# A change to a kernel

A Trainium2 kernel in raw Bass. Each change is traced through the code before it is run; then its result is given, and at the end why.

## The inputs

From the reference program:

~~~python
D_MODEL = 1024
BATCH = 1
SEQ = 256
DEPTH = 2
HEAD_DIM = 64
D_FF = 2816
MACARON_WEIGHT = 0.5
NORM_EPS = 1e-6
QBLK = 128
GATHER_QBLK = 16
NEG_INF = -1e30
FORCE_SCORE = 1e9
REL_BUCKETS = 32
REL_MAX_DIST = 1024
A_SLOT = 0
C_SLOT = 8
D_SLOT = 16
REL_SLOTS = 24
A_HEADS = 8
A_KV_HEADS = 2
A_WINDOW = 128
B_HEADS = 8
MLA_Q_RANK = 256
MLA_KV_RANK = 128
MLA_NOPE = 64
MLA_ROPE = 32
MLA_V = 64
ROPE_THETA = 10000.0
C_HEADS = 8
C_KV_HEADS = 2
CMP_BLOCK = 32
CMP_STRIDE = 16
CMP_HIDDEN = 256
SEL_BLOCK = 64
SEL_TOPK = 8
NSA_WINDOW = 256
D_HEADS = 8
MOBA_BLOCK = 256
MOBA_TOPK = 3
AB_COLS = (A_HEADS * HEAD_DIM, A_KV_HEADS * HEAD_DIM, A_KV_HEADS * HEAD_DIM, MLA_Q_RANK, MLA_KV_RANK, MLA_ROPE)
CD_COLS = (C_HEADS * HEAD_DIM,) + (C_KV_HEADS * HEAD_DIM,) * 6 + (3 * C_HEADS,) + (D_HEADS * HEAD_DIM,) * 3
AB_OUT = A_HEADS * HEAD_DIM + B_HEADS * MLA_V
CD_OUT = C_HEADS * HEAD_DIM + D_HEADS * HEAD_DIM
kernel_name = 'hybrid_swa_mla_nsa_moba_macaron'
def setup_inputs(seed: int = 0) -> dict:
    key = jax.random.key(seed)
    keys = iter(jax.random.split(key, 64))
    def normal(shape, scale):
        return scale * jax.random.normal(next(keys), shape, jnp.float32)
    def dense(fan_in, fan_out):
        return normal((fan_in, fan_out), fan_in ** -0.5)
    def gain(n):
        return 1.0 + normal((n,), 0.05)
    def add_ffn(d, prefix):
        d[prefix + '_pre'] = gain(D_MODEL)
        d[prefix + '_post'] = gain(D_MODEL)
        d[prefix + '_wg'] = dense(D_MODEL, D_FF)
        d[prefix + '_wu'] = dense(D_MODEL, D_FF)
        d[prefix + '_wd'] = dense(D_FF, D_MODEL)
    d = {}
    d['x'] = normal((BATCH, SEQ, D_MODEL), 1.0)
    d['rel_bias_table'] = normal((REL_BUCKETS, REL_SLOTS), 0.3)
    add_ffn(d, 'l0_ffn1')
    d['l0_mix_pre'] = gain(D_MODEL)
    d['l0_mix_post'] = gain(D_MODEL)
    d['l0_w_in'] = dense(D_MODEL, sum(AB_COLS))
    d['l0_sinks'] = normal((A_HEADS,), 0.5)
    d['l0_mla_q_norm'] = gain(MLA_Q_RANK)
    d['l0_mla_w_uq'] = dense(MLA_Q_RANK, B_HEADS * (MLA_NOPE + MLA_ROPE))
    d['l0_mla_kv_norm'] = gain(MLA_KV_RANK)
    d['l0_mla_w_ukv'] = dense(MLA_KV_RANK, B_HEADS * (MLA_NOPE + MLA_V))
    d['l0_w_out'] = dense(AB_OUT, D_MODEL)
    add_ffn(d, 'l0_ffn2')
    add_ffn(d, 'l1_ffn1')
    d['l1_mix_pre'] = gain(D_MODEL)
    d['l1_mix_post'] = gain(D_MODEL)
    d['l1_w_in'] = dense(D_MODEL, sum(CD_COLS))
    d['l1_nsa_pe_k'] = normal((CMP_BLOCK, HEAD_DIM), 0.3)
    d['l1_nsa_pe_v'] = normal((CMP_BLOCK, HEAD_DIM), 0.3)
    d['l1_nsa_wk1'] = dense(CMP_BLOCK * HEAD_DIM, CMP_HIDDEN)
    d['l1_nsa_wk2'] = dense(CMP_HIDDEN, HEAD_DIM)
    d['l1_nsa_wv1'] = dense(CMP_BLOCK * HEAD_DIM, CMP_HIDDEN)
    d['l1_nsa_wv2'] = dense(CMP_HIDDEN, HEAD_DIM)
    d['l1_w_out'] = dense(CD_OUT, D_MODEL)
    add_ffn(d, 'l1_ffn2')
    return d
def setup_inputs(seed=0):
    import zlib
    import numpy as np
    out = dict(_drawn_inputs(seed))
    spreads = {}
    factors = {'l0_sinks': 7.022,
     'l0_ffn2_post': 3.419,
     'l1_ffn1_post': 3.712,
     'l1_nsa_pe_k': 5.097,
     'l1_ffn2_pre': 2.966,
     'l1_ffn2_post': 4.397,
     'l1_mix_post': 3.24}
    for name, (base, spread) in spreads.items():
        noise = np.random.default_rng([zlib.crc32(name.encode()), seed]).standard_normal(out[name].shape)
        drawn = base * np.exp(spread * noise) if base else spread * noise
        out[name] = jnp.asarray(drawn.astype(out[name].dtype))
    for name, factor in factors.items():
        out[name] = (out[name] * factor).astype(out[name].dtype)
    return out
~~~

## The kernel

This version passes the check below. Parts that the changes do not touch are left out, as marked.

~~~python
import math
from contextlib import ExitStack
import numpy as np
import concourse.bass as bass
from concourse import mybir
F32 = mybir.dt.float32
F32R = mybir.dt.float32r
ALU = mybir.AluOpType
ACT = mybir.ActivationFunctionType
AX = mybir.AxisListType.X
P = 128
SEQ = 256
TILES = SEQ // P
D = 1024
KD = D // P
# ... lines 16 to 18 left out
HEAD = 64
HEADS = 8
BUCKETS, SLOTS, MAX_DIST = 32, 24, 1024
MLA_Q, MLA_KV, NOPE, ROPE = 256, 128, 64, 32
MLA_K = NOPE + ROPE
CMP_BLOCK, CMP_STRIDE, CMP_HID = 32, 16, 256
NCMP = (SEQ - CMP_BLOCK) // CMP_STRIDE + 1
CPAD = 16
CROW = 32
FB = 256
FBLOCKS = DFF // FB
FC = FB // P
# ... lines 31 to 47 left out
def trunk(nc, a, out):
# ... lines 49 to 74 left out
    job_base, n = {}, 0
    for name, k in job_counts:
        job_base[name] = n
        n += k
    XT_GROUPS = ((0,), (1, 2), (3, 4), (5, 6, 7))
    TURNS = {name: i for i, name in enumerate(("norm0", "norm1", "out0", "norm2", "norm3", "norm4", "out1", "norm5"))}
# ... lines 81 to 92 left out
    n_ss = n
    OUT = {"w_in0": [4, 8, 10], "up": [12, 17], "w_in1": [21, 23, 29, 31, 33, 35]}
    ATT = {"swa": 0, "mla": 1, "slc": 2, "win": 3, "moba": 4}
# ... lines 96 to 101 stand in the diff
            return ctx.enter_context(nc.sbuf_tensor(name, shape, dt))
        def sem(name):
            return ctx.enter_context(nc.semaphore(name))
        ps = ctx.enter_context(nc.psum_tensor("ps", [P, 8, 512], F32))
# ... lines 106 to 108 left out
        with nc.sbuf_tensor("sel_k", [P, DOWN], F32R) as sel_k:
# ... lines 110 to 123 left out
        bias = sb("bias", [P, 2 * HEADS, SEQ])
        with nc.sbuf_tensor("end_hi", [P, DOWN], F32R) as end_hi, nc.sbuf_tensor("end_lo", [P, DOWN], F32R) as end_lo, \
# ... lines 126 to 131 left out
        causal = sb("causal", [P, SEQ])
# ... lines 133 to 143 left out
        low = sb("low", [P, len(ATT) * UNITS])
        total = sb("total", [P, len(ATT) * UNITS])
        share = sb("share", [P, len(ATT) * UNITS])
        cmp_low = sb("cmp_low", [P, TILES, HEADS])
        cmp_sum = sb("cmp_sum", [P, TILES, HEADS])
# ... lines 149 to 159 left out
        val = heads[:, 10 * SEQ:14 * SEQ].rearrange("p (t c) -> p t c", t=TILES)
# ... lines 161 to 164 left out
        stage = xn
        bias_rows = logit[0:SLOTS, :, :].rearrange("p t c -> p (t c)")[:, 0:ROW]
        attn = raw_down[:, :].rearrange("p (t c) -> p t c", t=TILES)
        latent = val2[:, :, :, :].rearrange("p t a c -> p t (a c)")[:, :, 0:MLA_KV + ROPE]
        stack_q = end_hi[:, :].rearrange("p (s c) -> p s c", s=HEADS)
        stack_k = end_lo[:, 0:4 * SEQ].rearrange("p (low g c) -> p low g c", low=2, g=2)
        mla_qt = bias[:, HEADS:2 * HEADS, :]
        mla_kt = qk
# ... lines 173 to 175 left out
        mix_q = end_hi[:, :].rearrange("p (s c) -> p s c", s=HEADS)
        sel_keys = sel_k[:, :].rearrange("p (low c) -> p low c", low=2)[:, :, 512:1024]\
# ... lines 178 to 185 left out
        def moba_keys(hh):
            _, hi, lo = moba_slots(hh // 4, hh % 2)
# ... lines 188 to 197 left out
        def bias_of_slot(slot, keys):
            first = bias[:, slot, keys - 1:keys]
            return bass.AP(tensor=first.tensor, offset=first.offset, ap=[list(first.ap[0]), [-1, keys]])
        def in_turn(u):
            return ATT["mla"] * UNITS <= u < (ATT["mla"] + 1) * UNITS
# ... lines 203 to 209 stand in the diff
            return ps[:, 3 + u % 3, :] if in_turn(u) else ps[:, own_bank(u), 0:SEQ]
        def copied_by_act(u):
            return u // UNITS != ATT["mla"] and u % HEADS in (0, 2)
        def copied(u):
            mine = copied_by_act(u)
            return (pt_by_act if mine else pt_copied), sum(copied_by_act(v) == mine for v in range(u + 1))
        def prob_slot(u):
            return logit[:, u % 6, :] if u % 6 < 3 else gpost[:, (u % 6 - 3) * SEQ:(u % 6 - 2) * SEQ]
        def probt_slot(u):
            return probt[:, u % 4, :] if u % 4 < 3 else gpost[:, 3 * SEQ:4 * SEQ]
        x_landed = [[sem(f"x_landed{t}_{part}") for part in range(2)] for t in range(TILES)]
        first_landed = [[sem(f"first_landed{n}_{i}") for i in range(len(m))] for n, m in enumerate(FIRST_PIECES)]
# ... lines 222 to 226 left out
        rows_stored, first_bias_landed, bias_landed = sem("rows_stored"), sem("first_bias_landed"), sem("bias_landed")
        main_hi, main_lo = sem("main_hi"), sem("main_lo")
        d_hi, d_lo = sem("d_hi"), sem("d_lo")
# ... lines 230 to 236 left out
        t_ready, t_hi, t_done = sem("t_ready"), sem("t_hi"), sem("t_done")
# ... lines 238 to 241 left out
        proj_ready, proj_out = sem("proj_ready"), sem("proj_out")
# ... lines 243 to 245 left out
        scores_ready, logits_ready, probs_ready = sem("scores_ready"), sem("logits_ready"), sem("probs_ready")
        pt_ready, pt_copied, pt_by_act = sem("pt_ready"), sem("pt_copied"), sem("pt_by_act")
        pv_ready, head_out, share_step = sem("pv_ready"), sem("head_out"), sem("share_step")
# ... lines 249 to 256 left out
        stack_hi, keys_doubled = sem("stack_hi"), sem("keys_doubled")
        mix_hi, mix_doubled, kcmp_hi = sem("mix_hi"), sem("mix_doubled"), sem("kcmp_hi")
        moba_hi, moba_doubled, moba_zeroed = sem("moba_hi"), sem("moba_doubled"), sem("moba_zeroed")
        neg_sinks_ready = sem("neg_sinks_ready")
        cmp_t_ready, cmp_t_done, cmp_o_ready = sem("cmp_t_ready"), sem("cmp_t_done"), sem("cmp_o_ready")
# ... lines 262 to 317 left out
        def spread(ap, shape):
            return ap.unsqueeze(len(ap.shape)).to_broadcast(shape)
        def xt_bank(name, t, k):
# ... lines 321 to 332 stand in the diff
            return ps[0:MLA_K, MLA_BANKS[j], :].rearrange("p (k t) -> p k t", k=2)
        t_banks = []
        for job in range(sum(k for _, k in job_counts)):
            t_banks.append(SPARE_BANKS.get(job, 6 + sum(j not in SPARE_BANKS for j in range(job)) % 2))
# ... lines 337 to 350 left out
        def load_x(queue, t, parts=range(2)):
# ... lines 352 to 354 left out
        def load_bias(queue, first, count, landed):
            src = bass.AP(tensor=rows_dram.tensor, offset=first * ROW, ap=[[1, P], [ROW, count], [1, SEQ]])
            queue.dma_start(bias[:, 0:count, :], src).then_inc(landed, 16)
        @block.sync
        def _(sp):
# ... lines 360 to 443 left out
        def _(pool):
            steps = [0]
            def step(ins):
                steps[0] += 1
                ins.then_inc(const_step, 1)
                pool.wait_ge(const_step, steps[0])
            step(pool.memset(ident[:, :], 0.0))
            step(pool.affine_select(out=ident[:, :], in_=ident[:, :], compare_op=ALU.not_equal, fill=1.0,
                                    base=0, pattern=[[-1, P]], channel_multiplier=1))
# ... lines 453 to 471 left out
            step(pool.affine_select(out=causal[:, P:SEQ], in_=causal[:, P:SEQ], compare_op=ALU.is_ge, fill=BIG,
                                    base=0, pattern=[[-1, P]], channel_multiplier=1))
# ... lines 474 to 591 left out
        def _(act):
# ... lines 593 to 623 left out
            def turned_hi(name, t, gain=None, groups=range(len(XT_GROUPS))):
                base = TURNS[name]
# ... lines 626 to 649 left out
            def y_squares(s_no, t):
                for part in range(2):
# ... lines 652 to 655 left out
                    act.activation(ps[:, ((4, 7), (0, 1))[t][part], :], ps[:, 2 * t + part, :], ACT.Square,
                                   accum_out=sumsq[:, r:r + 1]).then_inc(ss_ready, 1)
# ... lines 658 to 677 left out
            def ffn(u, s_no):
# ... lines 679 to 711 left out
                def step(jc, g, which=(0, 1)):
                    if jc >= 1:
                        behind(jc - 1, g)
                    silu(jc, 0, g)
                    split_main(n0 + jc + 1, g, which)
                    silu(jc, 1, g)
# ... lines 718 to 744 left out
            def project_out(j0, s_no, copies, tiles=range(TILES)):
                for t in tiles:
                    r = rstd_base[f"pre{s_no}"] + t
                    act.wait_ge(rstd_ready, r + 1)
                    act.wait_ge(proj_ready, j0 + t + 1)
                    for dst, src in copies(t):
                        act.activation(dst, src, ACT.Copy, scale=rstd[:, r:r + 1]).then_inc(proj_out, 1)
            def copy(u):
                keys = P * (u % UNITS // HEADS + 1)
                act.wait_ge(pt_ready, u + 1)
# ... lines 755 to 769 stand in the diff
                        copy(u - 2)
                    if u < UNITS and n % HEADS == HEADS - 1:
                        act.wait_ge(sink_added, t + 1)
                        cols = slice(HEADS * t, HEADS * (t + 1))
                        act.activation(sink_exp[:, cols], sink_exp[:, cols], ACT.Exp).then_inc(sink_done, 1)
# ... lines 775 to 777 left out
            j0 = proj_base["w_in0"]
# ... lines 779 to 781 left out
            act.wait_ge(proj_out, OUT["w_in0"][0])
# ... lines 783 to 793 left out
            act.wait_ge(t_ready, job_base["ka"] + 1)
            for g in range(2):
                rows = slice(64 * g, 64 * g + 64)
                act.activation(stack_k[rows, 0, g, :], t_bank(job_base["ka"])[rows, :], ACT.Copy).then_inc(stack_hi, 1)
# ... lines 798 to 802 left out
            def queries_hi(t):
                act.wait_ge(t_ready, job_base["qa"] + t + 1)
                for par in range(2):
                    src, hi, _ = stacked_q(t, par)
                    act.activation(hi, src, ACT.Copy, scale=scale_a).then_inc(stack_hi, 1)
            queries = lambda t: [(stage[:, t, 256:640], ps[:, t, 0:384])]
            project_out(j0 + 4, 1, queries, tiles=(0,))
            load_table(ACT.Exp)
            queries_hi(0)
            project_out(j0 + 4, 1, queries, tiles=(1,))
# ... lines 813 to 818 stand in the diff
                               ACT.Copy, scale=rstd[:, lat + 1:lat + 2]).then_inc(proj_out, 1)
            exps("swa")
            split_main(n0 + 4)
            def latent_kv(t, b, values):
                scale = rstd[:, lat + 2 + t:lat + 3 + t]
                kv = ps[:, 2 + 2 * t + b, :].rearrange("p (h c) -> p h c", h=4)
                if values:
                    act.activation(val[:, t, 256 * b:256 * b + 256].rearrange("p (h c) -> p h c", h=4),
                                   kv[:, :, NOPE:2 * NOPE], ACT.Copy, scale=scale).then_inc(proj_out, 1)
                else:
                    act.activation(mla_k[:, t, 4 * b:4 * b + 4, 0:NOPE], kv[:, :, 0:NOPE], ACT.Copy, scale=scale)\
                       .then_inc(proj_out, 1)
            def turned_mla(j):
                _, hh = MLA_TURNS[j]
                act.wait_ge(mla_turned, j + 1)
                act.activation(mla_kt[0:MLA_K, hh:hh + 2, :], mla_bank(j), ACT.Copy).then_inc(mla_k_done, 1)
# ... lines 835 to 842 left out
            exps("mla", aside={0: lambda: turned_mla(5), 2: lambda: turned_mla(7)})
# ... lines 844 to 852 left out
            j0 = proj_base["w_in1"]
# ... lines 854 to 876 left out
            for i in range(2):
                act.wait_ge(t_ready, job_base["qc"] + i + 1)
                for par in range(2):
                    src, hi, _ = mixed_q(i, par)
                    act.activation(hi, src, ACT.Copy, scale=scale_a).then_inc(mix_hi, 1)
# ... lines 882 to 887 left out
            act.wait_ge(t_ready, job_base["qc"] + 2)
# ... lines 889 to 894 left out
            act.wait_ge(t_ready, job_base["kw"] + 1)
            project_out(j0 + 8, 4, lambda t: [(stage[:, t, 512:1024], ps[:, 4 + t, :])], tiles=(0,))
            for t in range(TILES):
                act.wait_ge(proj_out, OUT["w_in1"][2])
                act.activation(gate[:, t, :], gate[:, t, :], ACT.Exp, scale=-1.0).then_inc(gate_exp, 1)
            for t in range(TILES):
                act.wait_ge(cmp_step, 4 * t + 4)
                act.activation(cmp_view(t), cmp_view(t), ACT.Exp, scale=-1.0).then_inc(cmp_e, 1)
            project_out(j0 + 8, 4, lambda t: [(stage[:, t, 512:1024], ps[:, 4 + t, :])], tiles=(1,))
# ... lines 904 to 909 stand in the diff
                    for par in range(2):
                        rows = slice(64 * par, 64 * par + 64)
                        act.activation(moba_slots(i, par)[part][rows, :, :], t_bank_two(job)[rows, :, :], ACT.Copy,
                                       scale=scale).then_inc(moba_hi, 1)
            project_out(j0 + 10, 4, lambda t: [(val[:, t, :], ps[:, 2 + t, :])], tiles=(1,))
            exps("slc", "win", "moba")
            turned_hi("out1", 0)
            act.wait_ge(pv_ready, UNITS * len(ATT))
# ... lines 918 to 922 left out
        def _(pe):
# ... lines 924 to 929 left out
            def turn(job, parts):
                in_bank = [j for j in range(job) if t_banks[j] == t_banks[job]]
                if in_bank:
                    pe.wait_ge(t_done, in_bank[-1] + 1)
# ... lines 934 to 962 left out
            def product(n, t, width, bank, lo=None, chunks=None, midway={}, span=range(KD)):
                for k in span:
# ... lines 965 to 968 left out
                    if n < len(FIRST_PIECES):
                        piece = [i for i in range(len(FIRST_PIECES[n])) if first_start(n, i) == k]
                        for i in piece:
                            with_main, count = first_count(n, i)
# ... lines 973 to 976 left out
                        for i in piece:
                            with_main, count = first_count(n, i)
# ... lines 979 to 992 left out
            def ffn(u, s_no, aside=None):
                n0, d0 = first_block[STAGES[s_no]], u * FBLOCKS
                def gate_up(jc, g, between=None, tiles=range(TILES)):
                    n = n0 + jc
                    first = isinstance(jc, int) and jc == 0
# ... lines 998 to 1005 left out
                def turn_end(t):
# ... lines 1007 to 1009 left out
                    for c in range(FC):
                        at = c * SEQ + t * P
# ... lines 1012 to 1036 left out
                def turn_first():
                    pe.wait_ge(h_ready, 2)
                    for t in range(TILES):
                        for c in range(FC):
                            at = c * SEQ + t * P
# ... lines 1042 to 1081 left out
            def project(n, job, width, bank, s_no=None, between=None, beside={}):
                for t in range(TILES):
                    if t == 1 and between:
                        between()
                    ins = product(n, t, width, bank + t, chunks=None if s_no is None else f"norm{s_no}",
                                  midway={KD - 1: lambda: turn_x(s_no, 1)} if s_no is not None and t == 0 else
                                  beside if t == 1 else {})
                    ins.then_inc(proj_ready, 1)
            def attention(*parts, turned=None, aside={}):
                base = UNITS * ATT[parts[0][0]]
                count = UNITS * len(parts)
                def scores(u):
                    if parts[0][0] == "mla" and (u - base) % 2 == 0 and u - base < HEADS:
                        pe.wait_ge(mla_q_done, (u - base) // 2 + 1)
                        pe.wait_ge(mla_k_done, (u - base) // 2 + 1)
                    if u == UNITS * ATT["mla"] + 1:
                        pe.wait_ge(proj_out, OUT["up"][0] + 3)
                    _, q_of, k_of, _ = parts[(u - base) // UNITS]
                    t, hh = u % UNITS // HEADS, u % HEADS
                    if in_turn(u):
                        pe.wait_ge(logits_ready, u - 2)
                    elif u - base >= 6:
                        pe.wait_ge(*copied(u - 6))
                    if u in (2, 3):
# ... lines 1106 to 1113 stand in the diff
                        pe.wait_ge(mix_doubled, 8)
                    if u == UNITS * ATT["moba"]:
                        pe.wait_ge(moba_doubled, 4)
                        pe.wait_ge(moba_zeroed, 4)
                    keys, width = k_of(hh), P * (t + 1)
                    q = q_of(hh)[:, t * P:(t + 1) * P]
                    for i, part in enumerate(keys):
                        ins = mm(score_bank(u)[:, 0:width], q, part[:, 0:width], i == 0, i == len(keys) - 1)
                    ins.then_inc(scores_ready, 1)
                def turn_probs(u):
                    t = u % UNITS // HEADS
                    pe.wait_ge(probs_ready, u + 1)
                    if u == UNITS * ATT["mla"]:
                        pe.wait_ge(proj_out, OUT["up"][1])
                    if in_turn(u):
                        pe.wait_ge(*copied(u - 3))
                    for kt in range(t + 1):
                        ins = pe.transpose(turned_bank(u)[:, kt * P:(kt + 1) * P], prob_slot(u)[:, kt * P:(kt + 1) * P],
                                           ident[:, :])
                    ins.then_inc(pt_ready, 1)
                def values(u):
# ... lines 1135 to 1149 stand in the diff
                        aside[n]()
                    if LAG_T <= n < count + LAG_T:
                        turn_probs(base + n - LAG_T)
                    if turned and n == count + LAG_T - 1:
                        pe.wait_ge(logits_ready, base + count)
                        for v in range(base + count - 6, base + count - 3):
                            pe.wait_ge(*copied(v))
                        pe.wait_ge(head_out, OUT_BEFORE[parts[-1][0]] + 1)
                        if turned == "out1":
                            pe.wait_ge(branch_added, 4)
# ... lines 1160 to 1165 stand in the diff
                    pe.wait_ge(head_out, heads_out)
                    turn_whole(attn, 1, turned)
                aside = {(0, 0): {KD // 2: turn_other}, (1, 0): {KD - 2: lambda: turn_x(s_no + 1, 0)}}
# ... lines 1169 to 1189 left out
            def turn_k_and_latents():
                pe.wait_ge(proj_out, OUT["w_in0"][1])
                turn_pairs("ka", lambda t, k: stage[:, t, 768:768 + P], 1)
                turn_pairs("lat", lambda t, k: stage[:, t, k * P:(k + 1) * P] if k < 2 else latent[:, t, 0:P], 3)
            def turn_queries(t):
                pe.wait_ge(proj_out, OUT["w_in0"][2] - 1 + t)
# ... lines 1196 to 1201 stand in the diff
            for t in range(TILES):
# ... lines 1203 to 1208 stand in the diff
                                    lat_lo[:, k, t * P:(t + 1) * P], w_hi[:, n % 2, cols], w_lo[:, n % 2, cols],
# ... lines 1210 to 1218 stand in the diff
            pe.wait_ge(main_lo, 2 * n + 2)
            for b in range(2):
                for t in range(TILES):
# ... lines 1222 to 1224 left out
            pe.wait_ge(head_out, OUT_BEFORE["mla"])
            pe.wait_ge(rope_step, ROPE_Q)
            def turn_mla(j):
                i, hh = MLA_TURNS[j]
# ... lines 1229 to 1235 left out
                for k in range(2):
                    for t in range(TILES):
                        ins = pe.transpose(mla_bank(j)[:, k, t * P:(t + 1) * P], src[:, t, hh + k, :], ident[:, :])
                ins.then_inc(mla_turned, 1)
            turn_mla(0)
            pe.wait_ge(rope_step, ROPE_ALL)
            pe.wait_ge(proj_out, OUT["up"][0] + 2)
# ... lines 1243 to 1250 stand in the diff
            n0 = first_block["l1_mix"]
            j0 = proj_base["w_in1"]
            project(n0, j0 + 0, 512, 4, s_no=4)
            def turn_compressed_inputs():
                pe.wait_ge(proj_out, OUT["w_in1"][0])
# ... lines 1256 to 1270 left out
            def turn_q():
                pe.wait_ge(proj_out, OUT["w_in1"][1])
# ... lines 1273 to 1307 left out
            def turn_compressed_probs_and_q():
# ... lines 1309 to 1311 left out
                        ins = pe.transpose(ps[:, t, g * P:(g + 1) * P],
                                           hid_rows[:, t, g, :, :].rearrange("p a c -> p (a c)"), ident[:, :])
                    ins.then_inc(cmp_t_ready, 1)
# ... lines 1315 to 1340 stand in the diff
        def _(dve):
            outs = [0]
            shares = [0]
# ... lines 1344 to 1355 left out
            def split_first(n, i):
                part = first_piece(n, i)
                with_main, count = first_count(n, i)
                dve.wait_ge((first_hi, main_hi)[with_main], count)
# ... lines 1360 to 1409 left out
            def ffn(u, s_no, aside=None):
# ... lines 1411 to 1416 left out
                def turn_h(jc, g):
# ... lines 1418 to 1420 left out
                    turned = ps[:, 6, :].rearrange("p (c t r) -> p t c r", c=FC, t=TILES)
# ... lines 1422 to 1447 left out
                def step(jc, g, which=(0, 1)):
                    if jc >= 1:
                        behind(jc - 1, g)
                    mul(jc, 0, g)
                    split_main(n0 + jc + 1, g(2 * (n0 + jc + 1) + 1, 2), which)
                    mul(jc, 1, g)
                    turn_h(jc, g)
# ... lines 1455 to 1484 left out
            def attention(*parts, turned=None, aside={}):
                base = UNITS * ATT[parts[0][0]]
                count = UNITS * len(parts)
                def logits(u):
                    name, bias_of, _ = parts[(u - base) // UNITS]
                    t, hh = u % UNITS // HEADS, u % HEADS
                    keys = P * (t + 1)
                    dve.wait_ge(scores_ready, u + 1)
                    if u >= 6:
                        dve.wait_ge(pt_ready, u - 5)
                    first = neg_sinks[:, hh:hh + 1] if name == "swa" else 3.0e38
                    dve.tensor_tensor_reduce(prob_slot(u)[:, 0:keys], score_bank(u)[:, 0:keys],
                                             bias_of(hh, keys), 1.0, first, ALU.add, ALU.min,
                                             low[:, u:u + 1]).then_inc(logits_ready, 1)
                    if name == "swa" and hh == HEADS - 1:
                        dve.wait_ge(logits_ready, u + 1)
                        cols = slice(u + 1 - HEADS, u + 1)
                        dve.tensor_tensor(sink_exp[:, cols], low[:, cols], sinks[:, :], ALU.add).then_inc(sink_added, 1)
                def copy(u):
                    keys = P * (u % UNITS // HEADS + 1)
                    dve.wait_ge(pt_ready, u + 1)
# ... lines 1506 to 1512 stand in the diff
                        aside[n]()
                    if LAG_T <= n < count + LAG_T:
                        if not copied_by_act(base + n - LAG_T):
                            copy(base + n - LAG_T)
                        summed = n - LAG_T + 1
                        if summed % HEADS == 0:
                            parts[(summed - 1) // UNITS][2][0]((summed // HEADS - 1) % TILES)
                    if turned and n == count + LAG_T:
                        turned_lo(turned, 0)
                    done = n - LAG_V
# ... lines 1523 to 1528 stand in the diff
            def finish_plain(name, col, extra=None, gate_no=None, add=False):
                def columns(t):
                    return slice(UNITS * ATT[name] + HEADS * t, UNITS * ATT[name] + HEADS * (t + 1))
                def shares_of(t):
                    cols = columns(t)
                    dve.wait_ge(probs_ready, UNITS * ATT[name] + HEADS * (t + 1))
                    source = total[:, cols]
                    if extra is not None:
                        dve.wait_ge(sink_done, t + 1)
                        link(dve.tensor_tensor(share[:, cols], source, sink_exp[:, HEADS * t:HEADS * (t + 1)], ALU.add))
                        source = share[:, cols]
                    link(dve.reciprocal(share[:, cols], source))
                    if gate_no is not None:
                        link(dve.tensor_tensor(share[:, cols], share[:, cols],
                                               gate[:, t, HEADS * gate_no:HEADS * (gate_no + 1)], ALU.mult))
                def scale(t):
                    weights = spread(share[:, columns(t)], [P, HEADS, HEAD])
                    outs[0] += 1
                    if add:
                        if branches[0] > 0:
                            dve.wait_ge(branch_added, branches[0])
                        branches[0] += 1
                        dve.tensor_tensor(branch, head_bank(t), weights, ALU.mult).then_inc(head_out, 1)
                    else:
                        dst = attn[:, t, col:col + 512].rearrange("p (h d) -> p h d", h=HEADS)
                        dve.tensor_tensor(dst, head_bank(t), weights, ALU.mult).then_inc(head_out, 1)
                return shares_of, scale
# ... lines 1556 to 1592 left out
            ins.then_inc(t_done, 1)
            for k in range(3):
                job = job_base["lat"] + k
                dve.wait_ge(t_hi, k + 1)
                dve.scalar_tensor_tensor(lat_lo[:, k, :], t_bank(job), gcol[:, G_Q + k:G_Q + k + 1],
                                         lat_hi[:, k, :].bitcast(F32), ALU.mult, ALU.subtract).then_inc(t_done, 1)
            split_main(n0 + 3)
            lat = rstd_base["lat"]
            def queries_lo(t):
# ... lines 1602 to 1605 left out
                ins.then_inc(t_done, 1)
            def latent_queries(b):
                dve.wait_ge(up_ready, 1 + b)
                dve.tensor_scalar(mla_q[:, 0, 4 * b:4 * b + 4, :], ps[:, 2 + b, 0:384].rearrange("p (h c) -> p h c", h=4),
                                  rstd[:, lat:lat + 1], None, ALU.mult).then_inc(up_q_out, 1)
            queries_lo(0)
            dve.wait_ge(rstd_ready, lat + 4)
            latent_queries(0)
            queries_lo(1)
            latent_queries(1)
# ... lines 1616 to 1622 stand in the diff
                if values:
                    dst, src = val[:, t, 256:512].rearrange("p (h c) -> p h c", h=4), kv[:, :, NOPE:2 * NOPE]
                else:
                    dst, src = mla_k[:, t, 4:8, 0:NOPE], kv[:, :, 0:NOPE]
                dve.tensor_scalar(dst, src, rstd[:, lat + 2 + t:lat + 3 + t], None, ALU.mult).then_inc(kv_out, 1)
            def turned_mla(j):
                _, hh = MLA_TURNS[j]
                dve.wait_ge(mla_turned, j + 1)
                dve.tensor_scalar(mla_qt[0:MLA_K, hh:hh + 2, :], mla_bank(j), -MLA_K ** -0.5, None, ALU.mult)\
                   .then_inc(mla_q_done, 1)
            latent_kv(0, False)
            latent_kv(0, True)
            latent_kv(1, False)
# ... lines 1636 to 1643 stand in the diff
                split_main(n0 + 6)
            join(1, split_next)
            ffn(1, 2)
# ... lines 1647 to 1650 left out
            def add_places(i, z):
# ... lines 1652 to 1661 left out
                ins.then_inc(t_done, 1)
# ... lines 1663 to 1713 left out
            for c in range(2):
                for g in range(2):
                    at = (2 * c + g) * NCMP
# ... lines 1717 to 1719 left out
            for t in range(TILES):
# ... lines 1721 to 1723 left out
                dve.tensor_tensor(cmp_view(t), sums[:, 0, :, :], off, ALU.add).then_inc(cmp_step, 1)
                dve.wait_ge(cmp_step, 4 * t + 1)
                dve.tensor_tensor(cmp_view(t), cmp_view(t), sums[:, 1, :, :], ALU.add).then_inc(cmp_step, 1)
# ... lines 1727 to 1732 left out
            dve.tensor_scalar(gate[:, :, :], gate[:, :, :], 1.0, None, ALU.add).then_inc(gate_done, 1)
# ... lines 1734 to 1736 left out
            for t in range(TILES):
# ... lines 1738 to 1740 left out
                dve.tensor_tensor(cmp_view(t), cmp_view(t), ok, ALU.mult).then_inc(cmp_p_ready, 1)
# ... lines 1742 to 1744 left out
            for j in range(4):
                rows = slice(32 * j, 32 * j + 32)
                dve.tensor_copy(vcmp[rows, :, j, :], ps[rows, 6, 0:2 * HEAD].rearrange("p (g d) -> p g d", g=2))\
                   .then_inc(cmp_kv_done, 1)
# ... lines 1749 to 1755 stand in the diff
                        rows, others = slice(64 * par, 64 * par + 64), slice(64 * (1 - par), 64 * (2 - par))
                        q, k_hi, k_lo = moba_slots(i, par)
                        src = t_bank_two(job)[rows, :, :]
                        dve.wait_ge(moba_hi, hi_count + 2 * i + par)
                        if name == "qd":
                            ins = dve.scalar_tensor_tensor(q[others, :, :], src, scale_a, q[rows, :, :].bitcast(F32),
                                                           ALU.mult, ALU.subtract)
# ... lines 1763 to 1780 stand in the diff
                split_main(n0 + 10)
            join(4, split_next)
            ffn(3, 5)
def rope_tables():
# ... lines 1785 to 1808 left out
~~~

## The check

Each version is built for the chip and then run in the instruction-level simulator with its race detector on. The run must end, and the outputs must be finite and agree with the reference within bounds. A version can fail by a data race, a semaphore race, a deadlock, NaN or inf, wrong values, a read of memory that it has not written, or a refusal by the build. The simulator fills memory that was never written with NaN and refuses most reads of bytes that still belong to an earlier tile. The race detector takes semaphore waits and drains, with what follows from them, as order. Queue order serves between TensorE's matmuls and transposes, except in the row-tile case below; on another engine it does not order a compute instruction's write after an earlier compute instruction's read, whatever the distance. It also counts as data races, when nothing orders them, two engines on one PSUM bank and 32-partition quadrant, reads included; two matmuls from different row tiles of one tiling mode into one bank and quadrant; and two Pool instructions in which different Q7 cores both read or both write the same 16 partitions, the cores being counted from each operand's start partition. A wait on an engine's compute instruction covers its earlier compute instructions. Most reads of SBUF or PSUM bytes last written under another tensor's name are refused, padding included.

## Change 1, to the kernel above

~~~diff
--- before.py
+++ after.py
@@ -96,6 +96,7 @@
     UNITS = TILES * HEADS
     OUT_BEFORE = {"swa": 0, "mla": 2, "slc0": 4, "slc": 6, "win": 8, "moba": 10, "end": 12}
     LAG_T, LAG_V = 3, 5
+    AHEAD = {"swa": 2, "slc": 3}
     G_PRE, G_Q, G_KV, G_PEK, G_PEV, G_ROWS = 0, 48, 50, 51, 67, 83
     with ExitStack() as ctx:
         def sb(name, shape, dt=F32):
@@ -203,7 +204,7 @@
         def own_bank(u):
             if u < UNITS * ATT["mla"]:
                 return u % 6
-            return (2, 0, 1, 4, 5, 3)[(u - UNITS * ATT["slc"]) % 6]
+            return (4, 5, 2, 3, 0, 1)[(u - UNITS * ATT["slc"]) % 6]
         def score_bank(u):
             return ps[:, u % 3, :] if in_turn(u) else ps[:, own_bank(u), SEQ:2 * SEQ]
         def turned_bank(u):
@@ -321,12 +322,13 @@
             i = next(i for i, group in enumerate(XT_GROUPS) if k in group)
             at = k - XT_GROUPS[i][0]
             if name.startswith("out"):
-                return ps[:, ((0, 1, 2, 6), (4, 5, 6, 7))[t][i], at * P:(at + 1) * P]
+                first = (4, 5, 2, 6) if name == "out1" else (0, 1, 2, 6)
+                return ps[:, (first, (4, 5, 6, 7))[t][i], at * P:(at + 1) * P]
             return ps[:, (4 if t == 0 else 0) + i, at * P:(at + 1) * P]
         def down_part(buf, part):
             return buf[:, :].rearrange("p (c n) -> p c n", c=FC)[:, :, part * 512:part * 512 + 512]
         SPARE_BANKS = {job_base["lat"] + 1: 4, job_base["lat"] + 2: 5,
-                       job_base["kvv"]: 1}
+                       job_base["kvv"]: 1, job_base["kd"]: 0, job_base["kd"] + 1: 1}
         MLA_TURNS = [(0, 0), (1, 0), (0, 2), (1, 2), (0, 4), (1, 4), (0, 6), (1, 6)]
         MLA_BANKS = (6, 1, 7, 0, 6, 7, 6, 7)
         def mla_bank(j):
@@ -755,15 +757,24 @@
                 if u >= 4:
                     act.wait_ge(pv_ready, u - 3)
                 act.activation(probt_slot(u)[:, 0:keys], turned_bank(u)[:, 0:keys], ACT.Copy).then_inc(pt_by_act, 1)
+            def exp(u):
+                keys = P * (u % UNITS // HEADS + 1)
+                act.wait_ge(logits_ready, u + 1)
+                act.activation(prob_slot(u)[:, 0:keys], prob_slot(u)[:, 0:keys], ACT.Exp,
+                               bias=low[:, u:u + 1], scale=-1.0, accum_out=total[:, u:u + 1]).then_inc(probs_ready, 1)
+            def exps_ahead(name):
+                for n in range(AHEAD[name]):
+                    exp(UNITS * ATT[name] + n)
             def exps(*names, aside={}):
                 base = UNITS * ATT[names[0]]
-                for u in range(base, base + UNITS * len(names)):
+                ahead = AHEAD.get(names[0], 0)
+                for u in range(base, base + ahead - 2):
+                    if copied_by_act(u):
+                        copy(u)
+                for u in range(base + ahead, base + UNITS * len(names)):
                     n = u % UNITS
                     t = n // HEADS
-                    keys = P * (t + 1)
-                    act.wait_ge(logits_ready, u + 1)
-                    act.activation(prob_slot(u)[:, 0:keys], prob_slot(u)[:, 0:keys], ACT.Exp,
-                                   bias=low[:, u:u + 1], scale=-1.0, accum_out=total[:, u:u + 1]).then_inc(probs_ready, 1)
+                    exp(u)
                     if u - base in aside:
                         aside[u - base]()
                     if u - base >= 2 and copied_by_act(u - 2):
@@ -813,6 +824,7 @@
             queries_hi(1)
             lat = rstd_base["lat"]
             act.wait_ge(rstd_ready, lat + 4)
+            exps_ahead("swa")
             for b in range(2):
                 act.wait_ge(up_ready, 3 + b)
                 act.activation(mla_q[:, 1, 4 * b:4 * b + 4, :], ps[:, 4 + b, 0:384].rearrange("p (h c) -> p h c", h=4),
@@ -904,6 +916,8 @@
             split_main(n0 + 8)
             project_out(j0 + 10, 4, lambda t: [(val[:, t, :], ps[:, 2 + t, :])], tiles=(0,))
             for name, part, scale in (("qd", 0, scale_a), ("kd", 1, 1.0)):
+                if name == "kd":
+                    exps_ahead("slc")
                 for i in range(2):
                     job = job_base[name] + i
                     act.wait_ge(t_ready, job + 1)
@@ -1106,8 +1120,12 @@
                         pe.wait_ge(up_q_out, u - 1)
                     if u in (4, 5):
                         pe.wait_ge(proj_out, OUT["up"][0] - 5 + u)
-                    if u == UNITS * ATT["slc"] + 5:
+                    if u == UNITS * ATT["slc"] + 2:
+                        pe.wait_ge(proj_out, OUT["w_in1"][5] - 1)
+                    if u == UNITS * ATT["slc"] + 3:
                         pe.wait_ge(proj_out, OUT["w_in1"][5])
+                    if u in (UNITS * ATT["slc"] + 4, UNITS * ATT["slc"] + 5):
+                        pe.wait_ge(t_done, job_base["kd"] + u - UNITS * ATT["slc"] - 3)
                     if u == UNITS * ATT["slc"]:
                         pe.wait_ge(mix_doubled, 4)
                     if u == UNITS * ATT["win"]:
@@ -1135,15 +1153,20 @@
                     name, _, _, v_of = parts[(u - base) // UNITS]
                     t, hh = u % UNITS // HEADS, u % HEADS
                     pe.wait_ge(*copied(u))
-                    if u == UNITS * ATT["slc"]:
-                        pe.wait_ge(t_done, job_base["kd"] + 2)
                     if hh == 0 and OUT_BEFORE[name] > 0:
                         pe.wait_ge(head_out, OUT_BEFORE[name] - 1 + t)
                     for kt in range(t + 1):
                         ins = mm(ps[:, 6 + t, hh * HEAD:(hh + 1) * HEAD], probt_slot(u)[:, kt * P:(kt + 1) * P],
                                  v_of(kt, hh), kt == 0, kt == t)
                     ins.then_inc(pv_ready, 1)
-                for n in range(count + LAG_V):
+                ahead = AHEAD.get(parts[0][0], 0)
+                def first_scores():
+                    for n in range(ahead):
+                        scores(base + n)
+                def run():
+                    for n in range(ahead, count + LAG_V):
+                        step(n)
+                def step(n):
                     if n < count:
                         scores(base + n)
                     if n in aside:
@@ -1160,6 +1183,7 @@
                         turn_whole(attn, 0, turned)
                     if n >= LAG_V:
                         values(base + n - LAG_V)
+                return first_scores, run
             def w_out(turned, n, s_no, heads_out):
                 def turn_other():
                     pe.wait_ge(xt_done, 16 * TURNS[turned] + KD)
@@ -1196,6 +1220,8 @@
                 job = job_base["qa"] + t
                 turn(job, [(t_bank_four(job)[:, k, :], stage[:, t, 256 + k * P:256 + (k + 1) * P]) for k in range(4)])
             project(n0 + 2, 4, 384, 0, between=turn_k_and_latents, beside={4: lambda: turn_queries(0)})
+            first_swa, run_swa = attention(("swa", lambda hh: stack_q[:, hh, :], lambda hh: (stack_k[:, 0, hh // 4, :], stack_k[:, 1, hh // 4, :]),
+                                            lambda kt, hh: stage[:, kt, 896 + HEAD * (hh // 4):896 + HEAD * (hh // 4) + HEAD]))
             n = n0 + len(MIX0_BLOCKS)
             pe.wait_ge(t_done, job_base["lat"] + 3)
             pe.wait_ge(main_lo, 2 * n + 1)
@@ -1203,6 +1229,10 @@
                 for b in range(2):
                     if t == 0 and b == 1:
                         turn_queries(1)
+                    if t == 1 and b == 1:
+                        pe.wait_ge(t_done, job_base["qa"] + 1)
+                        pe.wait_ge(keys_doubled, 4)
+                        first_swa()
                     for k in range(2):
                         cols = slice(k * 768 + b * 384, k * 768 + b * 384 + 384)
                         ins = three(ps[:, 2 + 2 * t + b, 0:384], lat_hi[:, k, t * P:(t + 1) * P],
@@ -1210,9 +1240,7 @@
                                     k == 0, k == 1)
                     ins.then_inc(up_ready, 1)
             pe.wait_ge(t_done, job_base["qa"] + 2)
-            pe.wait_ge(keys_doubled, 4)
-            attention(("swa", lambda hh: stack_q[:, hh, :], lambda hh: (stack_k[:, 0, hh // 4, :], stack_k[:, 1, hh // 4, :]),
-                       lambda kt, hh: stage[:, kt, 896 + HEAD * (hh // 4):896 + HEAD * (hh // 4) + HEAD]))
+            run_swa()
             for u in range(UNITS - 3, UNITS):
                 pe.wait_ge(*copied(u))
             pe.wait_ge(logits_ready, UNITS)
@@ -1243,8 +1271,9 @@
             for j in range(1, 4):
                 turn_mla(j)
             mla_aside = {0: lambda: turn_mla(4), 1: lambda: turn_mla(5), 2: lambda: turn_mla(6), 3: lambda: turn_mla(7)}
-            attention(("mla", lambda hh: mla_qt[0:MLA_K, hh, :], lambda hh: (mla_kt[0:MLA_K, hh, :],),
+            _, run_mla = attention(("mla", lambda hh: mla_qt[0:MLA_K, hh, :], lambda hh: (mla_kt[0:MLA_K, hh, :],),
                        lambda kt, hh: val[:, kt, hh * HEAD:(hh + 1) * HEAD]), turned="out0", aside=mla_aside)
+            run_mla()
             w_out("out0", n0 + 4, 1, OUT_BEFORE["slc0"])
             ffn(1, 2)
             ffn(2, 3)
@@ -1315,26 +1344,30 @@
                 pe.wait_ge(cmp_kv_done, 5)
                 turn_four("qd", 0)
             def turn_last_keys():
-                pe.wait_ge(proj_out, OUT["w_in1"][4])
+                pe.wait_ge(cmp_t_done, 2)
                 turn_four("kd", 512)
             def compressed_values(t):
-                pe.wait_ge(t_done, job_base["kd"] + 2)
+                pe.wait_ge(t_done, job_base["qd"] + 2)
                 pe.wait_ge(cmp_t_done, t + 1)
                 for g in range(2):
                     ins = mm(ps[:, 6 + t, g * 256:(g + 1) * 256], probt[:, t, g * P:(g + 1) * P],
                              vcmp[:, g, :, :].rearrange("p a d -> p (a d)"), True, True)
                 ins.then_inc(cmp_o_ready, 1)
-            pe.wait_ge(proj_out, OUT["w_in1"][3])
-            project(n0 + 7, j0 + 10, 512, 2, between=turn_compressed_probs_and_q,
-                    beside={5: turn_last_keys})
-            pe.wait_ge(proj_out, OUT["w_in1"][5] - 1)
-            attention(("slc", lambda hh: mix_q[:, hh, :], lambda hh: (sel_keys[:, 0, hh // 4, :], sel_keys[:, 1, hh // 4, :]),
+            first_last, run_last = attention(("slc", lambda hh: mix_q[:, hh, :], lambda hh: (sel_keys[:, 0, hh // 4, :], sel_keys[:, 1, hh // 4, :]),
                        lambda kt, hh: val2[:, kt, 0, HEAD * (hh // 4):HEAD * (hh // 4) + HEAD]),
                       ("win", lambda hh: mix_q[:, hh, :], lambda hh: (win_keys[:, 0, hh // 4, :], win_keys[:, 1, hh // 4, :]),
                        lambda kt, hh: val2[:, kt, 1, HEAD * (hh // 4):HEAD * (hh // 4) + HEAD]),
                       ("moba", lambda hh: moba_q[:, 4 * (hh % 2) + hh // 2, :], moba_keys,
-                       lambda kt, hh: val[:, kt, hh * HEAD:(hh + 1) * HEAD]), turned="out1",
-                      aside={0: lambda: compressed_values(0), 1: lambda: compressed_values(1)})
+                       lambda kt, hh: val[:, kt, hh * HEAD:(hh + 1) * HEAD]), turned="out1")
+            pe.wait_ge(proj_out, OUT["w_in1"][3])
+            def scores_ahead():
+                pe.wait_ge(proj_out, OUT["w_in1"][4])
+                first_last()
+            project(n0 + 7, j0 + 10, 512, 2, between=turn_compressed_probs_and_q,
+                    beside={3: scores_ahead, 5: turn_last_keys})
+            for t in range(TILES):
+                compressed_values(t)
+            run_last()
             w_out("out1", n0 + 8, 4, OUT_BEFORE["end"])
             ffn(3, 5)
         @block.vector
@@ -1506,7 +1539,14 @@
                     if u >= 4:
                         dve.wait_ge(pv_ready, u - 3)
                     dve.tensor_copy(probt_slot(u)[:, 0:keys], turned_bank(u)[:, 0:keys]).then_inc(pt_copied, 1)
-                for n in range(count + LAG_V + 1):
+                ahead = AHEAD.get(parts[0][0], 0)
+                def first_logits():
+                    for n in range(ahead):
+                        logits(base + n)
+                def run():
+                    for n in range(ahead, count + LAG_V + 1):
+                        step(n)
+                def step(n):
                     if n < count:
                         logits(base + n)
                     if n in aside:
@@ -1523,6 +1563,7 @@
                     if done > 0 and done % HEADS == 0:
                         dve.wait_ge(pv_ready, base + done)
                         parts[(done - 1) // UNITS][2][1]((done // HEADS - 1) % TILES)
+                return first_logits, run
             def head_bank(t):
                 return ps[:, 6 + t, :].rearrange("p (h d) -> p h d", h=HEADS)
             branches = [0]
@@ -1616,7 +1657,10 @@
             dve.wait_ge(neg_sinks_ready, 1)
             dve.wait_ge(first_bias_landed, 16)
             dve.wait_ge(d_lo, 2 * FBLOCKS)
-            attention(("swa", lambda hh, keys: bias_of_slot(hh, keys), finish_plain("swa", 0, extra=True)))
+            first_swa, run_swa = attention(("swa", lambda hh, keys: bias_of_slot(hh, keys),
+                                            finish_plain("swa", 0, extra=True)))
+            first_swa()
+            run_swa()
             def latent_kv(t, values):
                 dve.wait_ge(up_ready, 7 + t)
                 kv = ps[:, 3 + 2 * t, :].rearrange("p (h c) -> p h c", h=4)
@@ -1636,8 +1680,9 @@
             turned_mla(0)
             turned_mla(2)
             mla_aside = {0: lambda: turned_mla(4), 2: lambda: turned_mla(6)}
-            attention(("mla", lambda hh, keys: causal[:, SEQ - keys:SEQ], finish_plain("mla", 512)), turned="out0",
-                      aside=mla_aside)
+            _, run_mla = attention(("mla", lambda hh, keys: causal[:, SEQ - keys:SEQ], finish_plain("mla", 512)),
+                                   turned="out0", aside=mla_aside)
+            run_mla()
             turned_lo("out0", 1)
             def split_next():
                 dve.wait_ge(main_lo, 2 * (n0 + 6))
@@ -1749,7 +1794,20 @@
             for t in range(TILES):
                 dve.wait_ge(cmp_t_ready, t + 1)
                 dve.tensor_copy(probt[:, t, :], ps[:, t, 0:SEQ]).then_inc(cmp_t_done, 1)
+            def compressed_out(t):
+                dve.wait_ge(cmp_o_ready, t + 1)
+                outs[0] += 1
+                dve.tensor_tensor(attn[:, t, 0:512].rearrange("p (h d) -> p h d", h=HEADS), head_bank(t),
+                                  spread(cmp_sum[:, t, :], [P, HEADS, HEAD]), ALU.mult).then_inc(head_out, 1)
+            first_last, run_last = attention(("slc", lambda hh, keys: bias_of_slot(hh, keys), finish_plain("slc", 0, gate_no=1, add=True)),
+                      ("win", lambda hh, keys: bias_of_slot(hh, keys), finish_plain("win", 0, gate_no=2, add=True)),
+                      ("moba", lambda hh, keys: bias_of_slot(HEADS + hh, keys), finish_plain("moba", 512)), turned="out1",
+                      aside={3: lambda: compressed_out(0), 5: lambda: compressed_out(1)})
             for name, hi_count in (("qd", 1), ("kd", 5)):
+                if name == "kd":
+                    dve.wait_ge(bias_landed, 16)
+                    dve.wait_ge(d_lo, 6 * FBLOCKS)
+                    first_last()
                 for i in range(2):
                     job = job_base[name] + i
                     for par in range(2):
@@ -1763,18 +1821,7 @@
                         else:
                             ins = dve.tensor_tensor(k_lo[rows, :, :], src, k_hi[rows, :, :].bitcast(F32), ALU.subtract)
                     ins.then_inc(t_done, 1)
-            dve.wait_ge(d_lo, 6 * FBLOCKS)
-            def compressed_out(t):
-                dve.wait_ge(cmp_o_ready, t + 1)
-                outs[0] += 1
-                dve.tensor_tensor(attn[:, t, 0:512].rearrange("p (h d) -> p h d", h=HEADS), head_bank(t),
-                                  spread(cmp_sum[:, t, :], [P, HEADS, HEAD]), ALU.mult).then_inc(head_out, 1)
-            dve.wait_ge(bias_landed, 16)
-            attention(("slc", lambda hh, keys: bias_of_slot(hh, keys), finish_plain("slc", 0, gate_no=1, add=True)),
-                      ("win", lambda hh, keys: bias_of_slot(hh, keys), finish_plain("win", 0, gate_no=2, add=True)),
-                      ("moba", lambda hh, keys: bias_of_slot(HEADS + hh, keys), finish_plain("moba", 512)), turned="out1",
-                      aside={1: lambda: compressed_out(0),
-                             2: lambda: dve.wait_ge(cmp_o_ready, 2), 5: lambda: compressed_out(1)})
+            run_last()
             turned_lo("out1", 1)
             def split_next():
                 dve.wait_ge(main_lo, 2 * (n0 + 10))
~~~

### Trace

1. Hunks in order.
 - `AHEAD = {"swa": 2, "slc": 3}` is new.
 - `own_bank` for slc/win/moba becomes (4,5,2,3,0,1).
 - `xt_bank` for out1 tile 0 becomes banks 4,5,2,6.
 - `SPARE_BANKS` sends the kd jobs to banks 0 and 1.
 - ACT: `exp`, `exps_ahead` and a head of `exps` that does early copies. Calls are placed before the `up` copies and before kd.
 - PE scores: waits on `proj_out` 34 and 35 and on `t_done` kd+1 and kd+2. `values` loses its kd+2 wait. `attention` returns `first_scores, run`.
 - PE swa: two scores run before the last `up` product.
 - PE w_in1: `turn_last_keys` waits `cmp_t_done` 2, `compressed_values` waits qd+2 and moves before `run_last`, and three scores run at k=3 of tile 1.
 - DVE: the same split, `first_last` before kd, and `compressed_out` at asides 3 and 5.

2. scores(0) and scores(1) write banks 0 and 1, columns 256:384. Those banks held the queries product (columns 0:384), copied by ACT to `stage`. PE already passed `turn_queries(1)`, which waits `proj_out` at `OUT["w_in0"][2] - 1 + 1` = 10, after both copies. The open `up` work is in banks 2, 3 and 4, and the next product goes to bank 5. The banks are disjoint.

3. Are their operands ready? They read `stack_q[:, hh, 0:128]`, tile 0 only. PE waits `t_done` qa+1, incremented at the end of `queries_lo(0)`, and `keys_doubled` 4. `queries_lo(1)` writes the tile 1 columns at the same time, while PE reads tile 0 columns. Nothing is shared.

4. Can this order deadlock?
 - ACT waits `logits_ready` 1 and 2 before its `up_ready` 3 copy.
 - DVE reaches logits(0) after `latent_queries(1)`, which needs `up_ready` 2 (already given), and after `queries_lo(1)`, whose transposes PE issued before t=0, b=1.
 - PE issues `first_swa` before its last `up` product and needs only qa+1 and the doubled keys.
 - scores(2) waits `up_q_out` 1, from DVE before its logits. scores(4) waits `proj_out` 11, from ACT after exp(1).
 No cycle appears. The producers of `keys_doubled` and `neg_sinks_ready` are left out.

5. The ACT loop for swa: range(0, 0) is empty, then u=2 gives exp(2) and copy(0), as before. For mla, `ahead` is 0, so the first range is empty and the second complete. For slc, range(32, 33) gives copy(32), which waits `pt_ready` 33. Then exp(35) follows (33 is DVE's), then exp(36) and copy(34). PE n=3 issues scores(35) and turn_probs(32), needing `proj_out` 35 and `probs_ready` 33, both produced before ACT enters `exps`. Each unit is exponentiated and copied once.

6. Do the three early slc scores collide with the open projection? `project(n0 + 7, ..., 2)` uses bank 2 for tile 0 and bank 3 for tile 1. At k=3 of tile 1:
 - scores(32) goes to bank 4 and 33 to bank 5. `scores_ahead` waits `proj_out` 33, the last copy out of banks 4 and 5.
 - scores(34) goes to bank 2 and waits 34, the tile 0 copy of j0+10.
 - The open accumulation is in bank 3. The Trainium skill's PSUM page says that a `first_mm` clears bits only in its own 2 KiB bank, so the partial sum survives.
 Later, 35 in bank 3 waits 35. 36 in bank 0 waits kd+1 and 37 in bank 1 waits kd+2 (u − 32 − 3 = 1, 2). The count is exact.

7. Is `proj_out` 34 reachable while PE stands at k=3? Tile 0's `proj_ready` is incremented before `between()`. ACT copies it before its qd work. The qd transposes come in `turn_compressed_probs_and_q`, before k=3. DVE finishes qd from ACT's `moba_hi`, then waits `bias_landed`, `d_lo` and `scores_ready` 33 to 35. ACT then runs three exps and waits for `t_ready` of kd, which PE issues at k=5. No edge leads back to a kd result, as far as printed. The issuer of the bias DMA is left out; a queue that puts it behind `moba_doubled` would matter, but nothing printed shows that.

8. kd in banks 0 and 1: these held the compressed-probability transposes, read by DVE `tensor_copy(probt[:, t, :], ps[:, t, 0:SEQ])`. `turn_last_keys` waits `cmp_t_done` 2, both copies. The source `stage[:, :, 512:]` is covered by `proj_out` 33, waited at k=3. Bank 1's earlier job kvv gets the `in_bank` wait. Could the parity of later jobs shift? Two consecutive jobs leave the alternation, so later parities stay. ACT and DVE on one kd bank stay apart: DVE waits `moba_hi` for each 64-row half, so they sit in different quadrants or in order.

9. `compressed_values` writes banks 6 and 7 after qd+2. kd no longer lives there, so the weaker wait matches. The last bank 6 read of `cmp_kv_done` was awaited before qd. It reads `probt` slots 0 and 1. Who overwrites them? copy(32) on ACT (slot 0) and copy(33) on DVE (slot 1) wait `pt_ready` 33 and 34, PE instructions queued behind both compressed products. That wait covers the earlier reads, which replaces the removed aside at 2.

10. Head banks: values(32) waits `head_out` 5, given by `compressed_out(0)` at DVE n=3. DVE needs logits(35) before it, and PE's n=3 supplies that score before values at n=5. values(40) waits 6, given at DVE n=5. No stall forms, and bank 6 is not rewritten early.

11. Early logits write prob slots 32%6=2, 3 and 4, that is `logit[:, 2]` and two quarters of `gpost`. If the compressed rows lay in `logit`, their PE reads ended before `cmp_t_ready`, which DVE has awaited. The full aliases are left out. scores(38) reuses bank 4 only after `copied(32)`.

12. The out1 turn at n=50: waits cover copied(74), (75) and (76), whose banks by (42,43,44)%6 = 0,1,2 are 4, 5 and 2. These are exactly the new first three. Bank 6 is covered by `head_out` 11. Units 77, 78 and 79 use 3, 0 and 1, untouched. Tile 1 reuses 4, 5 and 6 after `xt_done` reaches 16·TURNS+8, all of tile 0's chunks. Output banks 0 and 1 are free once values(78) and values(79) awaited their copies, and bank 2 after that same `xt_done` wait. The new order is consistent.

13. Closures: `step` is defined before `run()` is called, `head_bank` exists before DVE's `compressed_out`, and `first_swa` has its values only in `run_swa`. mla still calls `run_mla`, with its asides 0 to 3 intact.

14. Weighing: no fault was found. The riskiest new access is scores(34) into bank 2 in the middle of the projection, closed by `pe.wait_ge(proj_out, OUT["w_in1"][5] - 1)`. Next is the kd transpose into banks 0 and 1, closed by `cmp_t_done` 2. The remaining doubt is a left-out queue order behind `bias_landed` or `mix_doubled`, which would appear as a deadlock. The forecast is a pass.

Verdict before the run: it passes the check (chance of passing: 82 in 100).

### Result

The version passed the check.

## Why change 1 passed

A near version failed with a data race:

~~~text
PsumBankConflict: PSUM bank conflict (core 0): PE WRITE(ps) and the earlier Activation READ(ps) both use PSUM bank 6, partitions 0-31, and nothing orders them: the earlier instruction is Activation instruction #508 and engine PE is only synchronized with Activation instructions through #507.
Prior Instruction I-1545 : ACT Activation wait:S[t_ready]>=14 out=[dt.float32r@down_lo_set+512:[[2048, 64], [1, 512]]] in=[dt.float32@ps_set+3072:[[4096, 64], [1, 512]], 0, -0.125, 0] func=ActivationFunctionType.Copy  update:S[moba_hi]++1
[cut]
~~~

From that version to this one:

~~~diff
--- before.py
+++ after.py
@@ -1348,5 +1348,5 @@
                 turn_four("kd", 512)
             def compressed_values(t):
-                pe.wait_ge(t_done, job_base["qd"] + 1 + t)
+                pe.wait_ge(t_done, job_base["qd"] + 2)
                 pe.wait_ge(cmp_t_done, t + 1)
                 for g in range(2):
~~~

The change moves the `kd` turns to banks 0 and 1 through `SPARE_BANKS`, and lets `compressed_values` start after `qd` alone. Its two products still write `ps[:, 6 + t, ...]`, banks 6 and 7, where the `qd` jobs live because they are not in `SPARE_BANKS`. The easiest place to break is the first product.

What keeps it right is `pe.wait_ge(t_done, job_base["qd"] + 2)`. DVE increments `t_done` once per `qd` job, after waiting for both of ACT's `moba_hi` copies of it, so the wait covers ACT's and DVE's reads of both jobs.

The near version waited `job_base["qd"] + 1 + t`, only the first job for t = 0. Its message names a PE write against an ACT read of bank 6, partitions 0-31, with scale -0.125 and `update:S[moba_hi]`: a `qd` copy. The PE instruction is cut, but the differing line makes it the product of `compressed_values(0)`. Since the first job's copies are covered by `qd` + 1, the unordered copy is likely that of the second job, which then holds bank 6 while the first holds bank 7; tile and job order are reversed.

The deciding rule is one PSUM bank and quadrant for two engines at a time, stated by the check, the message and the Trainium skill's page on PSUM, which measures `PSUM_COLLISION`. Whether this pair would overlap on a chip was not run.

The trace in hindsight. The forecast was right. Step 9 decided it: it matched the weaker wait `qd` + 2 to banks 6 and 7 once `kd` had left them, though it never said which `qd` job holds which bank, the point the near version got wrong. Recounted: `proj_out` 10, 11, 33, 34 and 35, `t_done` `kd` + 1 and + 2, `head_out` 5, 6 and 11, and units 74 to 76 in banks 4, 5 and 2 all agree with the code. Steps 4 and 7 left open the producers of `keys_doubled` and the queue behind `bias_landed`, and step 11 the aliases of the compressed rows; these rested on left-out lines, and the pass settles them for the simulator only.

To carry over. When a wait on a run of turn jobs is weakened because some jobs moved to other PSUM banks, work out from the bank alternation which remaining job holds each bank written next, and wait for that job. Do not assume that job i shares a bank with tile i.
